# A change to a kernel

A Trainium2 kernel in Tile. Each change is traced through the code before it is run; then its result is given, and at the end why.

## The inputs

From the reference program:

~~~python
D_MODEL = 1024
BATCH = 1
SEQ = 512
DEPTH = 1
HEAD_DIM = 64
N_Q_HEADS = 8
N_KV_HEADS = 2
Q_GROUP = N_Q_HEADS // N_KV_HEADS
ATTN_WIDTH = N_Q_HEADS * HEAD_DIM
KV_WIDTH = N_KV_HEADS * HEAD_DIM
WINDOW = 128
ATTN_BLOCK = 128
ROPE_DIM = HEAD_DIM // 4
ROPE_THETA = 500000.0
N_G_HEADS = 8
G_HEAD_DIM = 64
GMLP_WIDTH = N_G_HEADS * G_HEAD_DIM
CHUNK = 128
MIX_WIDTH = ATTN_WIDTH + GMLP_WIDTH
IN_WIDTH = ATTN_WIDTH + 2 * KV_WIDTH + 2 * GMLP_WIDTH
SPLITS = (ATTN_WIDTH, ATTN_WIDTH + KV_WIDTH, ATTN_WIDTH + 2 * KV_WIDTH,
          ATTN_WIDTH + 2 * KV_WIDTH + GMLP_WIDTH)
N_EXPERTS = 32
TOP_K = 4
D_EXPERT = D_MODEL
SWIGLU_LIMIT = 7.0
SWIGLU_ALPHA = 1.702
EXPERT_BLOCK = 256
LN_EPS = 1e-5
DEEPNORM_ALPHA = (2.0 * DEPTH) ** 0.25
DEEPNORM_BETA = (8.0 * DEPTH) ** -0.25
kernel_name = "hybrid_swa_sink_gmlp_moe_deepnorm"
_first_inputs = setup_inputs
_narrow_inputs = setup_inputs
~~~

The reference program's inputs, by name, type and shape:

~~~text
x: float32 [1, 512, 1024]
positions: int32 [1, 512]
ln_in_g: float32 [1024]
ln_in_b: float32 [1024]
w_in: float32 [1, 1024, 1792]
b_in: float32 [1, 1792]
sinks: float32 [1, 8]
gn_g: float32 [1, 64]
gn_b: float32 [1, 64]
w_s: float32 [1, 8, 128, 128]
b_s: float32 [1, 8, 128]
w_out: float32 [1, 1024, 1024]
b_out: float32 [1, 1024]
ln1_g: float32 [1, 1024]
ln1_b: float32 [1, 1024]
w_router: float32 [1, 1024, 32]
b_router: float32 [1, 32]
w_gate_up: float32 [1, 32, 1024, 2048]
b_gate_up: float32 [1, 32, 2048]
w_down: float32 [1, 32, 1024, 1024]
b_down: float32 [1, 32, 1024]
ln2_g: float32 [1, 1024]
ln2_b: float32 [1, 1024]
~~~

## The kernel

This version passes the check below. Parts that the changes do not touch are left out, as marked.

~~~python
import math
from contextlib import ExitStack, contextmanager
import numpy as np
import concourse.bass as bass
import concourse.tile as tile
from concourse import mybir
from concourse._compat import with_exitstack
from concourse.masks import make_identity
F32 = mybir.dt.float32
F32R = mybir.dt.float32r
BF = mybir.dt.bfloat16
F16 = mybir.dt.float16
# ... lines 13 to 16 left out
OP = mybir.AluOpType
AX = mybir.AxisListType
PSUM = bass.MemoryType.PSUM
P = 128
D = 1024
S = 512
T = S // P
KT = D // P
# ... lines 25 to 28 left out
TOPK = 4
EPS = 1e-5
ALPHA = 2.0 ** 0.25
SEED = 1597463007.0 - 4194304.0
MAGIC = 12582912.0
NEG = -1e30
NRING_A = 3
NRING_B = 5
# ... lines 37 to 46 stand in the diff
GNM = [1, 0, 0, 0]
RES = [0, 2, 2, 5, 8]
LOOK = 4
AHEAD = 2
GRAB = [9, 6, 3, 3]
WARM = [6, 8]
INV_FREQ = [float(v) for v in np.float32(500000.0) ** (-np.arange(0, 16, 2, dtype=np.float32) / np.float32(16))]
def _bits(v, n):
    m, e = math.frexp(v)
    return math.ldexp(round(math.ldexp(m, n)), e - n)
PI2 = 2.0 * math.pi
C1 = 6.28125
C2 = _bits(PI2 - C1, 11)
C3 = PI2 - C1 - C2
R1 = math.remainder(4096.0, PI2)
R1H = _bits(R1, 11)
R1L = R1 - R1H
R2 = math.remainder(4194304.0, PI2)
# ... lines 65 to 71 stand in the diff
                      w_gu, b_gu, w_dn, b_dn, ln2_g, ln2_b, out, plan=PLAN):
    nc = tc.nc
    def rows(ap, n):
        return bass.AP(tensor=ap.tensor, offset=ap.offset, ap=[[0, P], [1, n]])
    const = ctx.enter_context(tc.tile_pool(name="const", bufs=1))
    ring = ctx.enter_context(tc.tile_pool(name="ring", bufs=NRING_A, reuse_waits="tile"))
    dram = ctx.enter_context(tc.tile_pool(name="dram", bufs=1, space=bass.MemoryType.DRAM))
    h1d = dram.tile([S, D], F32, name="h1d")
    keep = ctx.enter_context(tc.tile_pool(name="keep", bufs=1))
# ... lines 81 to 87 left out
    def ps_acc():
        return ps[0].tile([P, 2, 512], F32, name="acc", bufs=3)
    def ps_m():
        return ps[0].tile([P, 512], F32, name="misc", bufs=2)
    rings = [(ring, NRING_A)]
    turn = [0]
    def ring_tile(shape):
        if len(rings) == 1:
            return ring.tile(shape, F32, name="raw")
        i = turn[0]
        turn[0] = (i + 1) % sum(n for _, n in rings)
        for pool, n in rings:
            if i < n:
                return pool.tile(shape, F32, name="raw")
            i -= n
    def load_w(src):
        raw = ring_tile([P, 4, 512])
        nc.sync.dma_start(out=raw, in_=src)
        return raw
    last = {}
    @contextmanager
    def in_order():
        traced = nc.cur_bb.bb.instructions
        n = len(traced)
        yield
        for i in traced[n:]:
            if i.engine in last:
                tc.add_manual_dep(i, last[i.engine].name, mybir.DependencyInfo(
                    mybir.DependencyClass.NoSync, mybir.DependencyReason.DATA), reason="in_order")
            last[i.engine] = i
    def split_half(src, eng=None):
        hi = split.tile([P, 2, 512], F32R, name="hi")
        lo = split.tile([P, 2, 512], F32R, name="lo")
        nc.scalar.copy(out=hi, in_=src)
        (eng or nc.vector).tensor_sub(lo, src, hi)
        return hi, lo
    class Stream:
        def __init__(self):
            self.raw, self.parts, self.taken, self.done = [], {}, 0, 0
        def add(self, raw):
            self.raw.append(raw)
        def ahead(self, eng=None):
            raw = self.raw[self.done // 2]
            self.parts[self.done] = split_half(raw[:, 2 * (self.done % 2):2 * (self.done % 2) + 2], eng)
            self.done += 1
        def take(self, look=LOOK, eng=None):
            q = self.taken
            self.taken += 1
            while self.done <= q + look and self.done < 2 * len(self.raw):
                self.ahead(eng)
            return self.parts.pop(q)
    stream = Stream()
    def neg_rsqrt(pool, dst, src, shape, scale, tag, vec=None):
# ... lines 141 to 143 left out
        vec.tensor_scalar(a, src, scale / 2, EPS / 2, op0=OP.mult, op1=OP.add)
        vec.tensor_scalar(y.bitcast(I32), a.bitcast(I32), -0.5, SEED, op0=OP.mult, op1=OP.add)
# ... lines 146 to 162 left out
    nx, nl, ns = 2 * words.count("XX"), words.count("L") + words.count("N"), 2 * words.count("SS")
    assert words[0] == words[-1] == "N" and nx + nl + ns == E
    nxt = {"X": 1, "L": 1 + nx, "S": nx + nl}
    steps = []
    for i, w in enumerate(words):
        n = len(w)
        kind = "L" if w == "N" else w[0]
        if i:
            steps.append((w, list(range(nxt[kind], nxt[kind] + n))))
            nxt[kind] += n
        else:
            steps.append((w, [0]))
    def halved(i):
        return steps[i][0] == "L"
    def units(i):
        w, rs = steps[i]
        if w == "XX":
            return [(rs[0], 0, False), (rs[1], 0, False), (rs[0], P, True)]
        return [(rs[0], 0, w == "SS")]
    def parts(i, u):
        if u[2]:
# ... lines 184 to 190 stand in the diff
        r = steps[i][1][m]
        if i == 0:
            return 0
        if r not in regs:
            regs[r] = nc.sync.value_load(order[0:1, r:r + 1], min_val=0, max_val=E - 1)
        return regs[r]
    weights = []
    class Weights:
        def __init__(self, i, raw):
# ... lines 200 to 206 stand in the diff
        h = 2 - w.left
        w.left -= 1
        unused[0] += 1
        hi, lo = (msplit.tile([P, 2, 512], F32R, name=a) for a in ("hi", "lo"))
        nc.scalar.copy(out=hi, in_=w.raw[:, 2 * h:2 * h + 2])
        nc.vector.tensor_sub(lo, w.raw[:, 2 * h:2 * h + 2], hi)
        w.parts.append((hi, lo))
    def fetch(i, m, j):
# ... lines 215 to 224 stand in the diff
        weights.append(Weights(i, raw))
    def fetch_cols(i, m, c):
        raw = ring_tile([P, 4, 512])
        for j in range(2):
            src = dnv[0, bass.ds(expert(i, m), 1), 2 + j].rearrange("o p (q d) -> p (o q) d", q=2)
# ... lines 230 to 242 stand in the diff
            i, m, j = todo.pop(0)
            if i < NS - 1 or j < 10:
                fetch(i, m, j)
            else:
                fetch_cols(i, m, j - 10)
    def pick(ap, k):
        a = (k // 2) * 2 * P + k % 2
        return ap[:, a:a + 2 * P - 1:2]
    ident = const.tile([P, P], F32)
    make_identity(nc, ident)
    hn = keep.tile([P, T, D], F32, name="hn")
    with ExitStack() as pc:
        def rpool(stack, name, bufs):
            return stack.enter_context(tc.tile_pool(name=name, bufs=bufs, side="right", reuse_waits="tile"))
# ... lines 257 to 262 left out
        nc.gpsimd.tensor_copy(identr, ident)
# ... lines 264 to 269 left out
        nc.sync.dma_start(out=hn[:, 0], in_=xs[:, 0])
# ... lines 271 to 273 left out
        nc.sync.dma_start(out=hn[:, 1], in_=xs[:, 1])
        raws.append(load_w(win[:, 4:8, 0:512]))
        for t in (2, 3):
            nc.sync.dma_start(out=hn[:, t], in_=xs[:, t])
# ... lines 278 to 293 left out
        raw_kv = ring.tile([P, 4, 512], F32, name="raw")
        nc.sync.dma_start(out=raw_kv.rearrange("p a b -> p (a b)").rearrange("p (k n) -> p k n", n=256),
                          in_=win[:, :, 512:768])
        raws.append(raw_kv)
# ... lines 298 to 309 left out
        for dst, src in ((sink_t, rows(sinks, NQ)), (bst, b_sT), (gng, rows(gn_g, HD)), (gnb, rows(gn_b, HD)), (wst, w_sT)):
            nc.sync.dma_start(out=dst, in_=src)
# ... lines 312 to 322 left out
        for raw in raws:
            stream.add(raw)
        gbp = ps_m()
        nc.tensor.transpose(gbp[:, 0:16], gbt, ident[0:16, 0:16])
        gb = pst.tile([P, 2, KT], F32, name="gb")
        nc.vector.tensor_copy(gb.rearrange("p a k -> p (a k)"), gbp[:, 0:16])
        tT = pw.tile([P, 2, KT, S], F32R, name="tT")
        def split_T(src_p, k):
            nc.scalar.copy(out=tT[:, 0, k], in_=src_p)
            nc.vector.tensor_sub(tT[:, 1, k], src_p, tT[:, 0, k])
        def three(o, t, k, hi, lo, first, last):
            a = tT[:, 0, k, t * P:(t + 1) * P]
            b = tT[:, 1, k, t * P:(t + 1) * P]
            nc.tensor.matmul(o, lhsT=a, rhs=hi, start=first, stop=False)
            nc.tensor.matmul(o, lhsT=a, rhs=lo, start=False, stop=False)
            nc.tensor.matmul(o, lhsT=b, rhs=hi, start=False, stop=last)
        st = {}
        def bn(t, j):
            if t not in st:
                st[t] = wk.tile([P, 2, 6], F32, name="st%d" % t, bufs=1)
            nc.vector.bn_stats(st[t][:, j], hn[:, t, j * 512:(j + 1) * 512])
        def norm_in(ts):
            mv = wk.tile([P, len(ts), 2], F32, name="mv%d" % len(ts))
            for j, t in enumerate(ts):
                nc.vector.bn_aggr(mv[:, j], st[t])
            r, b = finish(wk, mv, len(ts))
            for j, t in enumerate(ts):
                nc.vector.tensor_scalar(hn[:, t], hn[:, t], r[:, j:j + 1], b[:, j:j + 1], op0=OP.mult, op1=OP.add)
        def turn_in(ts, q, eng):
            n = len(ts)
            kn = 4 // n
            cols = slice(ts[0] * P, (ts[0] + n) * P)
# ... lines 355 to 506 left out
        def gating():
            for c, dst in ((512, gv), (0, gu)):
                acc = [ps_one() for _ in range(T)]
# ... lines 510 to 520 left out
            acc = [ps_one() for _ in range(T)]
# ... lines 522 to 530 left out
        first = []
# ... lines 532 to 540 left out
        def turn_out(t, k0):
            src = gu if k0 else qk
# ... lines 543 to 545 left out
            pv = pt.rearrange("p (k q) -> p k q", k=4)
# ... lines 547 to 584 left out
        A = {}
# ... lines 586 to 763 left out
        rt = ctx.enter_context(tc.tile_pool(name="rt", bufs=1, reuse_waits="tile"))
# ... lines 765 to 778 left out
        nc.scalar.copy(out=wrh[:, :, 0], in_=wr)
        nc.gpsimd.tensor_sub(wrh[:, :, 1], wr, wrh[:, :, 0])
        E2 = 2 * E
# ... lines 782 to 795 left out
        before = rt.tile([P, P], BF, name="before")
# ... lines 797 to 830 left out
        bt = rt.tile([P, D], F32R, name="bt")
# ... lines 832 to 854 left out
        Q, L = {}, {}
# ... lines 856 to 861 left out
        def add(t, c):
            if t not in Q:
                Q[t] = wk2.tile([P, 4], F32, name="q1")
            h = hn[:, t, c * 512:(c + 1) * 512]
            a = L[t] if c else first[0][t]
            nc.vector.scalar_tensor_tensor(h, a, 1.0, h, op0=OP.mult, op1=OP.add, accum_out=Q[t][:, c:c + 1])
        def center(t):
            q = Q[t]
            nc.vector.tensor_scalar(q[:, 2:3], q[:, 0:1], q[:, 1:2], -1.0 / D, op0=OP.add, op1=OP.mult)
            hT = L[t, "h"] = wk2.tile([P, KT, 2, P], F32R, name="hT", bufs=1)
            nc.scalar.activation(hT.rearrange("p k a q -> p (k a q)")[:, 0:D], hn[:, t], AF.Square, bias=q[:, 2:3], scale=1.0, accum_out=q[:, 3:4])
            gm = L[t, "g"] = wk2.tile([P, D], F32, name="gm", bufs=2)
            for c in range(2):
                cs = slice(c * 512, c * 512 + 512)
                nc.vector.scalar_tensor_tensor(gm[:, cs], hn[:, t, cs], q[:, 2:3], l1[0][:, cs], op0=OP.add, op1=OP.mult)
# ... lines 877 to 879 left out
        def turn_h(t):
            hT = L[t, "h"]
            for c in range(2):
                pt = ps_m()
                for j in range(4):
                    k = c * 4 + j
                    nc.tensor.transpose(pt[:, j * P:(j + 1) * P], L[t, "g"][:, k * P:(k + 1) * P], ident)
                pv = pt.rearrange("p (k q) -> p k q", k=4)
                ks = slice(c * 4, c * 4 + 4)
                nc.scalar.copy(out=hT[:, ks, 0], in_=pv)
                nc.vector.tensor_sub(hT[:, ks, 1], pv, hT[:, ks, 0])
        def logits(t):
            hT, pl = L[t, "h"], L[t]
            for k in range(KT):
                nc.tensor.matmul(pl[0:2 * E, 0:2 * P], lhsT=wrh[:, k].rearrange("p a e -> p (a e)"), rhs=hT[:, k],
                                 start=k == 0, stop=k == KT - 1)
            lt = wk.tile([2 * E, 2 * P], F32, name="lt")
            nc.scalar.copy(out=lt, in_=pl[0:2 * E, 0:2 * P])
            L[t, "t"] = lt
        def gather_logits(t):
            lt = L[t, "t"]
            pl = L[t, "l"] = ps_m()
            for j in range(2):
                nc.tensor.matmul(pl[:, 0:E], lhsT=lt[:, j * P:(j + 1) * P], rhs=two, start=j == 0, stop=j == 1)
        def scaled(t):
            r, g = Q[t][:, 3:4], L[t, "g"]
            if t < T - 1:
                nc.scalar.activation(hn[:, t], g, AF.Copy, scale=r)
                nc.gpsimd.tensor_add(hn[:, t], hn[:, t], l1[1])
            else:
                for c in range(2):
                    cs = slice(c * 512, (c + 1) * 512)
                    nc.vector.scalar_tensor_tensor(hn[:, t, cs], g[:, cs], r, l1[1][:, cs], op0=OP.mult, op1=OP.add)
        def store(t):
            nc.scalar.dma_start(out=h1d[t * P:(t + 1) * P, :], in_=hn[:, t])
        def route(t):
            lg = wk.tile([P, E], F32, name="lg")
            nc.vector.scalar_tensor_tensor(lg, L[t, "l"][:, 0:E], Q[t][:, 3:4], brt, op0=OP.mult, op1=OP.add)
            L[t, "lg"] = lg
        def first_hit(t):
            lg = L[t, "lg"]
# ... lines 921 to 927 left out
            nc.vector.scalar_tensor_tensor(v0[:, t:t + 1], o, 1.0, hitb, op0=OP.add, op1=OP.mult)
            nc.vector.tensor_scalar(oh0[:, t], slot1[:, 0:P], v0[:, t:t + 1], None, op0=OP.is_equal)
        def pick4(t):
            lg = L[t, "lg"]
# ... lines 932 to 936 left out
            nc.scalar.activation(tk[:, 1], m8[:, 0:4], AF.Exp, bias=tk[:, 2, 0:1], scale=1.0,
# ... lines 938 to 945 left out
            L[t, "k"] = tk, eq
        def gates(t):
            tk, eq = L[t, "k"]
# ... lines 949 to 954 left out
        def places(t):
            if not pp:
                pq.append(ps_pair("accD"))
                pp.append(pq[0][:, 0])
# ... lines 959 to 963 left out
        oh0 = rt.tile([P, T, P], F32, name="oh")
        v0 = rt.tile([P, T], F32, name="v0")
        xp = []
        def place0(t):
            nc.vector.scalar_tensor_tensor(v0[:, t:t + 1], pp[0][:, t * E:t * E + 1], 1.0, M2[:, t, 0:1],
                                           op0=OP.add, op1=OP.mult)
            nc.vector.tensor_scalar(oh0[:, t], slot1[:, 0:P], v0[:, t:t + 1], None, op0=OP.is_equal)
        def warm(n):
            o = ps_one() if n else None
            for _ in range(n):
                nc.tensor.matmul(o, lhsT=oneb, rhs=oneb[:, None, :].to_broadcast([P, 4, P]), start=True, stop=True)
# ... lines 975 to 981 stand in the diff
            for _ in range(n):
                grab(*grabbed.pop(0))
        rb = router_bias()
        for _ in range(FETCH):
            fetch_next()
        with in_order():
            for t in range(T):
                for k in range(4, KT):
                    out_half(t, k, sp2)
                add(t, 0)
# ... lines 992 to 1004 left out
                if t == 0:
                    next(rb)
                second(t, range(3, 5))
                if t == 0:
                    next(rb)
# ... lines 1010 to 1016 left out
                if t == 0:
                    next(rb)
                second(t, range(7, 8))
                add(t, 1)
# ... lines 1021 to 1024 left out
                if t == 0:
                    nc.scalar.copy(out=bt, in_=braw)
                    for j in (1, 3):
                        nc.gpsimd.tensor_sub(bt[j * E:(j + 1) * E], braw[j * E:(j + 1) * E], bt[j * E:(j + 1) * E])
# ... lines 1029 to 1046 left out
    mw = late.enter_context(tc.tile_pool(name="mw", bufs=2, reuse_waits="tile"))
    moe = late.enter_context(tc.tile_pool(name="moe", bufs=1, reuse_waits="tile"))
    XT, XG, SL, YH = {}, {}, {}, {}
    u0 = (0, 0, False)
    tab = mw.tile([P, T, 4, E], F32R, name="hT", bufs=HTB)
# ... lines 1052 to 1057 left out
    if NRING_C:
        rings.append((late.enter_context(tc.tile_pool(name="ringc", bufs=NRING_C, reuse_waits="tile")), NRING_C))
    turn[0] = FETCH
    for _ in range(10 - FETCH):
        fetch_next()
    def routing():
        M4 = mw.tile([P, T, 4, E], BF, name="sh", bufs=1)
        nc.vector.tensor_copy(M4, M2[:, :, None, :].to_broadcast([P, T, 4, E]))
        pc_ = ps_m()
# ... lines 1067 to 1069 left out
        pr_ = ps_m()
# ... lines 1071 to 1074 left out
        nc.vector.scalar_tensor_tensor(cc[:, 1:2], cc[:, 0:1], float(E), tmpc[:, 2:3], op0=OP.mult, op1=OP.add)
        rowk = mw.tile([P, E], F32, name="capr", bufs=1)
        nc.vector.scalar_tensor_tensor(rowk, pr_[:, 0:E], float(E), base, op0=OP.mult, op1=OP.add)
# ... lines 1078 to 1083 left out
        po_ = ps_m()
# ... lines 1085 to 1087 left out
    groups = [u for i in range(NS) for u in units(i)]
    step_of = {u: i for i in range(NS) for u in units(i)}
    def prep_t(u):
        both = u != u0 and halved(step_of[u])
        xT = [mw.tile([P, KT, P], F32R if both else F32, name="xT", bufs=XTB) for _ in range(1 + both)]
        XT[u] = xT
        xg = None if u == u0 else XG.pop(u)
        for c in range(2):
            if u == u0:
                pt = xp[c]
# ... lines 1098 to 1104 stand in the diff
            if both:
                nc.vector.tensor_sub(xT[1][:, ks], pv, xT[0][:, ks])
            yield
    def drain(g):
        for _ in g:
            pass
    with in_order():
        place_own(T - 1)
        drain(prep_t(u0))
        routing()
        while len(weights) < NRING_A + NRING_B + NRING_C:
            fetch_next()
        pv = pp[0][:, 0:T * E].rearrange("p (t e) -> p t e", e=E)
        nc.vector.scalar_tensor_tensor(tab[:, :, 3], pv, 1.0, M2, op0=OP.add, op1=OP.mult)
# ... lines 1119 to 1126 left out
    ps_m()
    trt = mw.tile([P, S], F32R, name="sh", bufs=1)
    def tables():
        pg = ps_m()
        for t in range(T):
            nc.tensor.transpose(pg[:, t * P:(t + 1) * P], tabf[:, t].rearrange("p a e -> p (a e)"), ident)
        nc.vector.tensor_copy(trt, pg)
        yield
        pg = ps_m()
# ... lines 1136 to 1138 left out
        pv = pg[:, 0:3 * T * E].rearrange("p (t j e) -> p j t e", j=3, t=T)
        nc.vector.tensor_copy(vpos, pv[:, 2])
        for j in range(2):
            nc.vector.tensor_copy(aux[:, :, :, 1 + j], pv[:, j])
        yield
        capr = mw.tile([P, E], F32, name="capr", bufs=1)
# ... lines 1145 to 1148 left out
        gover = mw.tile([P, T, E], F32, name="hT", bufs=HTB)
        nc.vector.tensor_tensor(gover, vpos, capr[:, None, :].to_broadcast([P, T, E]), op=OP.is_gt)
        ovs = mw.tile([P, E], F32, name="capr2", bufs=1)
        nc.vector.reduce_sum(ovs, gover.rearrange("p t e -> p e t"), axis=AX.X)
        pg = ps_m()
        nc.tensor.matmul(pg[0:1, 0:E], lhsT=onec, rhs=ovs, start=True, stop=True)
        nc.vector.tensor_copy(over[:, 0:E], pg[0:1, 0:E])
        ovt = mw.tile([1, 1], F32, name="ovt", bufs=1)
# ... lines 1157 to 1163 left out
    def residual():
        braw = mw.tile([3 * E, D], F32, name="sg")
        for j in range(3):
            nc.sync.dma_start(out=braw[j * E:(j + 1) * E], in_=b_dn[0])
        bdn = mw.tile([3 * E, D], F32R, name="y")
        nc.scalar.copy(out=bdn, in_=braw)
        nc.vector.tensor_sub(bdn[E:E2], braw[E:E2], bdn[E:E2])
        for t in range(T):
            for c in range(2):
                pg = ps_m()
                nc.tensor.matmul(pg, lhsT=trt[0:3 * E, t * P:(t + 1) * P], rhs=bdn[:, c * 512:(c + 1) * 512],
                                 start=True, stop=True)
                h = hn[:, t, c * 512:(c + 1) * 512]
                nc.vector.scalar_tensor_tensor(h, h, ALPHA, pg, op0=OP.mult, op1=OP.add)
                yield
    def prep(u):
# ... lines 1180 to 1187 left out
        pa = ps_m()
# ... lines 1189 to 1193 left out
        sl = mw.tile([P, 4], F32, name="sl", bufs=6 + AHEAD)
        idx = mw.tile([P, 1], I32, name="idx", bufs=AHEAD + 1)
        for q in range(P // wq):
            h = slice(q * wq, q * wq + wq)
# ... lines 1198 to 1201 left out
        xg = mw.tile([P, D], F32, name="xg", bufs=AHEAD)
        nc.gpsimd.indirect_dma_start(out=xg, out_offset=None, in_=h1d,
                                     in_offset=bass.IndirectOffsetOnAxis(ap=idx[:, :1], axis=0))
        XG[u] = xg
        yield
    def scatter(u):
        sh = mw.tile([P, S], F32R, name="sh", bufs=1)
        nc.vector.tensor_scalar(sh, itok, SL[u][:, 0:1], None, op0=OP.is_equal)
        y = YH[u]
        for t in range(T):
            for c in range(2):
                pt = ps_m()
                for a in range(2):
                    nc.tensor.matmul(pt, lhsT=sh[:, t * P:(t + 1) * P], rhs=y[:, a, c], start=a == 0, stop=a == 1)
                h = hn[:, t, c * 512:(c + 1) * 512]
                nc.vector.tensor_add(h, h, pt)
# ... lines 1218 to 1241 stand in the diff
                nc.tensor.matmul(outs[g], lhsT=lhs[0], rhs=hi[:, g], start=first, stop=False)
                nc.tensor.matmul(outs[g], lhsT=lhs[0], rhs=lo[:, g], start=False, stop=False)
            for g in range(2):
                nc.tensor.matmul(outs[g], lhsT=lhs[1], rhs=hi[:, g], start=False, stop=last)
        else:
            for g in range(2):
                for m, cs in parts(i, u):
                    nc.tensor.matmul(outs[g][cs], lhsT=lhs[0][:, cs], rhs=ws[m].raw[:, 2 * q + g], start=first, stop=last)
    def slots0():
        pa0 = ps_m()
        for t in range(T):
            nc.tensor.matmul(pa0[:, 0:2], lhsT=oh0[:, t], rhs=aux0[:, t], start=t == 0, stop=t == T - 1)
        SL[u0] = mw.tile([P, 4], F32, name="sl", bufs=6 + AHEAD)
        nc.vector.tensor_copy(SL[u0][:, 0:2], pa0[:, 0:2])
        yield
    side += [[slots0(), 2], [tables(), 0], [residual(), 0]]
    state = {}
    def begin(i):
        us = units(i)
        sels = []
        for r, off, pair in us:
            sel = mw.tile([P, P], F32R, name="sel", bufs=4)
            if pair:
                for q in range(2):
                    nc.vector.tensor_copy(sel[:, q * 64:q * 64 + 64], perm[:, r + q:r + q + 1].to_broadcast([P, 64]))
            else:
                nc.vector.tensor_copy(sel, perm[:, r:r + 1].to_broadcast([P, P]))
            sels.append(sel)
        state[i] = dict(us=us, sels=sels, pend=[], hT={}, dn=None)
    def load_group(u):
        n = groups.index(u)
        if u not in XG:
            yield from prep(u)
            yield 6
        yield from prep_t(u)
        for v in groups[n + 1:n + 1 + AHEAD]:
            if v not in SL:
                yield from prep(v)
# ... lines 1280 to 1304 stand in the diff
            fetch_next()
            ws.append(weights.pop(0))
        return ws
    def ready(i, ws, q):
        if halved(i):
            if len(ws[0].parts) <= q:
                split_next(ws[0])
            unused[0] -= 1
        room = NSPLIT_M - halved(i)
# ... lines 1314 to 1346 stand in the diff
                st["dn"].append(ps_acc())
        for k in range(half * 4, half * 4 + 4):
            if k % 2 == 0:
                ws = take(i)
# ... lines 1351 to 1358 stand in the diff
            ent = scat.pop(0)
            if ent in side:
                side.remove(ent)
                drain(ent[0])
    def output(u, a, y, c):
        gcol = SL[u][:, 1:2]
        nc.scalar.activation(y[:, 0, c], a, AF.Copy, scale=gcol)
        yield
        nc.vector.scalar_tensor_tensor(y[:, 1, c], a, gcol, y[:, 0, c], op0=OP.mult, op1=OP.subtract)
    def y_tile(u):
        settle(1)
        YH[u] = mw.tile([P, 2, 2, 512], F32R, name="y")
# ... lines 1371 to 1380 stand in the diff
        nc.sync.dma_start(out=gb2[:, 0], in_=rows(ln2_g, D))
        nc.sync.dma_start(out=gb2[:, 1], in_=rows(ln2_b, D))
        nc.gpsimd.tensor_scalar(gb2[:, 0], gb2[:, 0], -1.0, None, op0=OP.mult)
        return gb2
    HALVES = [slice(0, 512), slice(512, D)]
    def half_stats(w, t, c, junk):
        nc.vector.tensor_scalar(w[:, 1, c, t:t + 1], w[:, 0, c, t:t + 1], -2.0 / D, None, op0=OP.mult)
        nc.scalar.activation(junk, hn[:, t, HALVES[c]], AF.Square, bias=w[:, 1, c, t:t + 1], scale=1.0,
                             accum_out=w[:, 2, c, t:t + 1])
    def row_stats(w, ts, v):
# ... lines 1391 to 1403 left out
        v.tensor_scalar(a, a, 0.5 / D, EPS / 2, op0=OP.mult, op1=OP.add)
        yield
        v.tensor_scalar(y.bitcast(I32), a.bitcast(I32), -0.5, SEED, op0=OP.mult, op1=OP.add)
        yield
        for it in range(3):
# ... lines 1409 to 1412 left out
            if v is nc.vector:
# ... lines 1414 to 1418 left out
    def early_stats(w):
        drain(row_stats(w, slice(0, 2), nc.gpsimd))
        nc.gpsimd.tensor_mul(w[:, 1, 0, 0:2], w[:, 3, 0, 0:2], w[:, 3, 1, 0:2])
    def norm_out(w, gb2, left):
        zs = [ring.tile([P, 4, 512], F32, name="raw") for _ in range(2)]
# ... lines 1424 to 1426 left out
        def some(n):
            for _ in range(n):
                next(left, None)
        def store(t, c):
            nc.sync.dma_start(out=ov[:, t, c], in_=z[t][:, c])
        def first(t, c):
            nc.vector.scalar_tensor_tensor(z[t][:, c], hn[:, t, c], m[:, t:t + 1], gb2[:, 0, c], op0=OP.add, op1=OP.mult)
        def second(t, c):
            nc.vector.scalar_tensor_tensor(z[t][:, c], z[t][:, c], r[:, t:t + 1], gb2[:, 1, c], op0=OP.mult, op1=OP.add)
            store(t, c)
        def scaled(t, c):
            nc.scalar.activation(z[t][:, c], hn[:, t, c], AF.Identity, scale=r[:, t:t + 1], bias=nr[:, t:t + 1])
        some(2)
        first(1, lo)
        first(2, lo)
        some(2)
        first(2, hi)
        some(3)
        scaled(0, slice(0, D))
# ... lines 1446 to 1451 left out
        first(3, lo)
        some(3)
        first(3, hi)
# ... lines 1455 to 1459 left out
        store(0, lo)
        nc.vector.tensor_add(z[0][:, hi], z[0][:, hi], gb2[:, 1, hi])
        store(0, hi)
        second(3, lo)
        second(3, hi)
        store(1, hi)
    def ending():
# ... lines 1467 to 1474 stand in the diff
        nc.vector.tensor_scalar(sh, itok, SL[u][:, 0:1], None, op0=OP.is_equal)
        acc, y = st["dn"], y_tile(u)
        w = mw.tile([P, E], F32, name="capr", bufs=1).rearrange("p (a c t) -> p a c t", c=2, t=T)
        junk = ps_acc()[:, 0]
        def place(t, c):
            pt = ps_m()
            for j in range(2):
                nc.tensor.matmul(pt, lhsT=sh[:, t * P:(t + 1) * P], rhs=y[:, j, c], start=j == 0, stop=j == 1)
            h = hn[:, t, c * 512:(c + 1) * 512]
            nc.vector.scalar_tensor_tensor(h, pt, 1.0, h, op0=OP.mult, op1=OP.add, accum_out=w[:, 0, c, t:t + 1])
        for c in range(2):
            ws = take(i)
            for k in range(4, KT):
                for m, cs in parts(i, u):
                    nc.tensor.matmul(acc[c][cs, c], lhsT=st["hT"][u, 1][0][:, k % 4, cs], rhs=ws[m].raw[:, k - 4],
                                     start=False, stop=k == KT - 1)
        outs = [output(u, acc[c][:, c:c + 1], y, slice(c, c + 1)) for c in range(2)]
        with in_order():
            drain(outs[0])
            next(outs[1])
            blocks = [(t, c) for c in range(2) for t in range(T)]
            for q, (t, c) in enumerate(blocks):
                place(t, c)
                if q == 1:
                    drain(outs[1])
                if q:
                    half_stats(w, *blocks[q - 1], junk)
                if q == 6:
# ... lines 1503 to 1526 stand in the diff
    with tc.If(some > 0), ExitStack() as po:
        ob = po.enter_context(tc.tile_pool(name="ob", bufs=1))
        ow = po.enter_context(tc.tile_pool(name="ow", bufs=2))
        xa = ob.tile([P, 2, KT, S], F32R, name="xa")
        ha = ob.tile([P, 2, KT, S], F32R, name="ha")
        for t in range(T):
            xt = ow.tile([P, D], F32, name="xt")
            nc.sync.dma_start(out=xt, in_=h1d[t * P:(t + 1) * P, :])
            for k in range(KT):
                pt = ps_m()
                nc.tensor.transpose(pt[:, 0:P], xt[:, k * P:(k + 1) * P], ident)
                nc.vector.tensor_copy(xa[:, 0, k, t * P:(t + 1) * P], pt[:, 0:P])
                nc.vector.tensor_sub(xa[:, 1, k, t * P:(t + 1) * P], pt[:, 0:P], xa[:, 0, k, t * P:(t + 1) * P])
        gun = w_gu.rearrange("o e (k p) (g c j) -> o e k p g c j", p=P, g=2, c=4)
        dnn = w_dn.rearrange("o e (k p) (c j) -> o e k p c j", p=P, c=2)
        with tc.For_i(0, E, 1) as rv:
            more = nc.values_load(over[0:1, bass.ds(rv, 1)], min_val=0, max_val=S)
            with tc.If(more > 0):
# ... lines 1545 to 1547 left out
                def dense(src, c, k, raw_src, accs):
                    raw = ow.tile([P, 512], F32, name="raw2")
                    nc.sync.dma_start(out=raw.rearrange("p (g j) -> p g j", j=raw_src.shape[-1]), in_=raw_src)
                    hi = ow.tile([P, 512], F32R, name="hi2")
                    lo = ow.tile([P, 512], F32R, name="lo2")
                    nc.scalar.copy(out=hi, in_=raw)
                    nc.vector.tensor_sub(lo, raw, hi)
                    for t in range(T):
                        o = accs[t // 2][:, t % 2]
                        a, b = (src[:, j, k, t * P:(t + 1) * P] for j in range(2))
                        nc.tensor.matmul(o, lhsT=a, rhs=hi, start=k == 0, stop=False)
                        nc.tensor.matmul(o, lhsT=a, rhs=lo, start=False, stop=False)
                        nc.tensor.matmul(o, lhsT=b, rhs=hi, start=False, stop=k == KT - 1)
                for c in range(4):
# ... lines 1562 to 1564 left out
                    accs = [ps_acc(), ps_acc()]
                    for k in range(KT):
                        dense(xa, c, k, gun[0, bass.ds(ev, 1), k, :, :, c].rearrange("o p g j -> p (o g) j"), accs)
                    for t in range(T):
                        g = ow.tile([P, 2, 256], F32, name="g2")
                        nc.vector.tensor_add(g, accs[t // 2][:, t % 2].rearrange("p (g j) -> p g j", g=2), br)
                        nc.vector.tensor_scalar(g[:, 0], g[:, 0], 7.0, None, op0=OP.min)
                        nc.scalar.activation(g[:, 0], g[:, 0], AF.Gelu_apprx_sigmoid)
                        nc.vector.tensor_scalar(g[:, 1], g[:, 1], 7.0, -7.0, op0=OP.min, op1=OP.max)
                        nc.vector.scalar_tensor_tensor(g[:, 1], g[:, 1], 1.0, g[:, 0], op0=OP.add, op1=OP.mult)
                        pt = ps_m()
                        for j in range(2):
                            nc.tensor.transpose(pt[:, j * P:(j + 1) * P], g[:, 1, j * P:(j + 1) * P], ident)
                        pv = pt[:, 0:256].rearrange("p (k q) -> p k q", k=2)
                        ks, ts = slice(2 * c, 2 * c + 2), slice(t * P, (t + 1) * P)
                        nc.scalar.copy(out=ha[:, 0, ks, ts], in_=pv)
                        nc.vector.tensor_sub(ha[:, 1, ks, ts], pv, ha[:, 0, ks, ts])
                for c in range(2):
                    accs = [ps_acc(), ps_acc()]
                    for k in range(KT):
                        dense(ha, c, k, dnn[0, bass.ds(ev, 1), k, :, c].rearrange("o p j -> p o j"), accs)
                    for t in range(T):
                        h = hn[:, t, c * 512:(c + 1) * 512]
                        nc.vector.scalar_tensor_tensor(h, accs[t // 2][:, t % 2], gcol[:, t:t + 1], h,
                                                       op0=OP.mult, op1=OP.add)
        w = ob.tile([P, 4, 2, T], F32, name="w")
        for c in range(2):
            nc.vector.reduce_sum(w[:, 0, c], hn[:, :, c * 512:(c + 1) * 512], axis=AX.X)
# ... lines 1593 to 1595 left out
        norm_out(w, norm_params(), row_stats(w, slice(2, 4), nc.vector))
_OUT = (1, 512, 1024)
def _layout(i):
    i = {k: np.asarray(v) for k, v in i.items()}
    a = {
        "x": i["x"], "pos": i["positions"].reshape(T, P).T,
        "gb_in": np.concatenate([i["ln_in_g"].reshape(KT, P), i["ln_in_b"].reshape(KT, P)]),
# ... lines 1603 to 1605 left out
        "w_router": i["w_router"], "b_router": i["b_router"], "w_gu": i["w_gate_up"], "b_gu": i["b_gate_up"],
# ... lines 1607 to 1609 left out
def kernel(**inputs):
    import concourse.bacc as _bacc
    from concourse.bass_utils import run_bass_kernel_spmd as _run
    nc = _bacc.Bacc("TRN2", target_bir_lowering=False, num_devices=1)
    arrays, args = {}, []
    for name, a in _layout(inputs).items():
        arrays[f"in_{name}_dram"] = a
        args.append(nc.dram_tensor(f"in_{name}_dram", a.shape, mybir.dt.from_np(a.dtype), kind="ExternalInput").ap())
    args.append(nc.dram_tensor("out_0_dram", _OUT, F32, kind="ExternalOutput").ap())
# ... lines 1619 to 1622 left out
~~~

## The check

Each version is built for the chip and then run in the instruction-level simulator with its race detector on. The run must end, and the outputs must be finite and agree with the reference within bounds. A version can fail by a data race, a semaphore race, a deadlock, NaN or inf, wrong values, a read of memory that it has not written, or a refusal by the build. The simulator fills memory that was never written with NaN and refuses most reads of bytes that still belong to an earlier tile. Tile gives a tile its slot at its first write; tiles of one tag take their slots in the order in which the code first writes them, while other ready work may be reordered; a deadlock over slots is found when the kernel is built.

## Change 1, to the kernel above

~~~diff
--- before.py
+++ after.py
@@ -37,10 +37,10 @@
 NRING_C = 2
 FETCH = 8
 XTB = 5
-HTB = 3
+HTB = 4
 NSPLIT = 6
 NSPLIT_M = 4
-LAG = 4
+NEAR = 3
 FILL1 = [1, 4, 2, 3, 3, 3, 4, 1, 6]
 FILL2 = [6, 4, 4, 6, 10, 3, 3, 6, 2]
 GN = [4, 4, 4, 5]
@@ -65,7 +65,7 @@
 R2H = _bits(R2, 11)
 R2L = R2 - R2H
 PIF = 3.1415925
-PLAN = "N XX L SS L SS L L SS L SS L L SS L SS L L SS L L SS N"
+PLAN = "N SS XX SS L SS L SS L SS L SS L SS L SS L SS L SS N"
 @with_exitstack
 def kernel_body(ctx: ExitStack, tc: tile.TileContext, x, pos, gb_in, w_in, b_in, sinks,
                       gn_g, gn_b, w_sT, b_sT, w_out, b_out, ln1_g, ln1_b, w_router, b_router,
@@ -184,7 +184,8 @@
             return [(0, slice(0, 64)), (1, slice(64, P))]
         return [(steps[i][1].index(u[0]), slice(0, P))]
     order = keep.tile([1, E], I32, name="order")
-    guv = w_gu.rearrange("o e (k p q) (g c j) -> o e k p q c g j", p=P, q=2, g=2, c=2)
+    guw = w_gu.rearrange("o e (k p) n -> o e k p n", p=P)
+    guv = w_gu.rearrange("o e (k q p) (g c j) -> o e k q p c g j", p=P, q=2, g=2, c=2)
     dnv = w_dn.rearrange("o e (k p q) d -> o e k p (q d)", p=P, q=2)
     regs = {}
     def expert(i, m):
@@ -200,7 +201,7 @@
             self.raw, self.left, self.parts = raw, 2 * halved(i), []
     unused = [0]
     def split_ahead(n):
-        for w in weights[:max(0, len(weights) - LAG)]:
+        for w in weights[:NEAR]:
             while w.left and unused[0] < n:
                 split_next(w)
     def split_next(w):
@@ -215,10 +216,14 @@
         e = expert(i, m)
         raw = ring_tile([P, 4, 512])
         sel = e if i == 0 else bass.ds(e, 1)
-        if j < 8:
+        if j < 8 and steps[i][0] != "XX":
+            src = guw[0, e, j] if i == 0 else guw[0, sel, j].rearrange("o p n -> p (o n)")
+            nc.sync.dma_start(out=raw.rearrange("p a b -> p (a b)"), in_=src)
+        elif j < 8:
             c, k = divmod(j, 4)
-            src = guv[0, e, k, :, :, c] if i == 0 else guv[0, sel, k, :, :, c].rearrange("o p q g j -> p (o q) g j")
-            nc.sync.dma_start(out=raw.rearrange("p (q g) j -> p q g j", g=2), in_=src)
+            for q in range(2):
+                nc.sync.dma_start(out=raw[:, 2 * q:2 * q + 2],
+                                  in_=guv[0, sel, k, q, :, c].rearrange("o p g j -> p (o g) j"))
         else:
             src = dnv[0, e, j - 8] if i == 0 else dnv[0, sel, j - 8].rearrange("o p n -> p (o n)")
             nc.sync.dma_start(out=raw.rearrange("p a b -> p (a b)"), in_=src)
@@ -230,13 +235,18 @@
             nc.sync.dma_start(out=raw[:, 2 * j:2 * j + 2], in_=src[:, :, c * 512:(c + 1) * 512])
         weights.append(Weights(i, raw))
     NS = len(steps)
-    seq = []
-    for i in range(NS):
-        alone = "XX" in (steps[i][0], steps[i - 1][0])
-        d1 = [(i - 1, "D1")] if i else []
-        seq += (d1 + [(i, "A")] if alone else [(i, "A")] + d1) + [(i, "B"), (i, "D0")]
-    seq.append((NS - 1, "D1"))
-    span = {"A": range(0, 4), "B": range(4, 8), "D0": range(8, 10), "D1": range(10, 12)}
+    seq = [(0, "U")]
+    for i in range(1, NS):
+        down = [(i - 1, "D0"), (i - 1, "D1")]
+        up = [(i, "A"), (i, "B"), (i, "D0"), (i, "D1")] if steps[i][0] == "XX" else [(i, "U")]
+        if steps[i - 1][0] == "XX":
+            seq += up
+        elif steps[i][0] == "XX":
+            seq += down + up
+        else:
+            seq += up + down
+    seq += [(NS - 1, "D0"), (NS - 1, "D1")]
+    span = {"U": range(0, 8), "A": range(0, 4), "B": range(4, 8), "D0": range(8, 10), "D1": range(10, 12)}
     todo = [(i, m, j) for i, ph in seq for j in span[ph] for m in range(len(steps[i][1]))]
     def fetch_next():
         if todo:
@@ -975,7 +985,7 @@
         def grab(t, k):
             if not xp:
                 xp.extend([ps_one(), ps_one()])
-            nc.tensor.matmul(xp[k // 4][:, k % 4 * P:(k % 4 + 1) * P], lhsT=pick(hn[:, t], k), rhs=oh0[:, t],
+            nc.tensor.matmul(xp[k // 4][:, k % 4 * P:(k % 4 + 1) * P], lhsT=hn[:, t, k * P:(k + 1) * P], rhs=oh0[:, t],
                              start=t == 0 and k % 4 == 0, stop=t == T - 1 and k % 4 == 3)
         grabbed = [(t, k) for t in range(T) for k in range(KT)]
         def grabs(n):
@@ -1098,7 +1108,7 @@
             else:
                 pt = ps_m()
                 for j in range(4):
-                    nc.tensor.transpose(pt[:, j * P:(j + 1) * P], pick(xg, c * 4 + j), ident)
+                    nc.tensor.transpose(pt[:, j * P:(j + 1) * P], xg[:, (c * 4 + j) * P:(c * 4 + j + 1) * P], ident)
             pv = pt.rearrange("p (k s) -> p k s", k=4)
             ks = slice(4 * c, 4 * c + 4)
             nc.scalar.copy(out=xT[0][:, ks], in_=pv)
@@ -1218,24 +1228,32 @@
                 yield
     side = []
     clock = [0]
-    def pump():
-        clock[0] += 1
-        for ent in side:
+    urgent = []
+    def pump(n=1):
+        for _ in range(n):
+            clock[0] += 1
+            while urgent and next(urgent[0], urgent) is urgent:
+                urgent.pop(0)
+            if not urgent:
+                pump_side()
+    def pump_side():
+        for ent in list(side):
             if ent[1] <= clock[0]:
                 try:
                     ent[1] = clock[0] + (next(ent[0]) or 0)
+                    return
                 except StopIteration:
                     side.remove(ent)
-                    return pump()
-                return
+    def flush():
+        while urgent:
+            drain(urgent.pop(0))
     def drain_all():
         while side:
             drain(side.pop(0)[0])
     def chain(gs):
         for g in gs:
             yield from g
-    def products(i, u, outs, lhs, k, ws, first, last):
-        q = k % 2
+    def products(i, u, outs, lhs, q, ws, first, last):
         if halved(i):
             hi, lo = ws[0].parts[q]
             for g in range(2):
@@ -1280,25 +1298,28 @@
     def plan_prep(i):
         if i + 1 < NS:
             side.insert(2 if i == 0 else 0, [chain([load_group(u) for u in units(i + 1)]), 0])
-    def swiglu(i, accs, c):
+    def swiglu(i, u, acc, c):
         st = state[i]
-        for u, acc in zip(st["us"], accs):
-            g = mw.tile([P, 2, 512], F32, name="sg")
-            nc.vector.tensor_scalar(g[:, 0], acc[:, 0], 7.0, None, op0=OP.min)
-            nc.scalar.activation(g[:, 0], g[:, 0], AF.Gelu_apprx_sigmoid)
-            nc.vector.tensor_scalar(g[:, 1], acc[:, 1], 7.0, -7.0, op0=OP.min, op1=OP.max)
-            nc.vector.scalar_tensor_tensor(g[:, 1], g[:, 1], 1.0, g[:, 0], op0=OP.add, op1=OP.mult)
-            def tr(u=u, g=g):
-                pt = ps_m()
-                for j in range(4):
-                    nc.tensor.transpose(pt[:, j * P:(j + 1) * P], pick(g[:, 1], j), ident)
-                both = halved(i)
-                hT = st["hT"][u, c] = [mw.tile([P, 4, P], F32R if both else F32, name="hT", bufs=HTB) for _ in range(1 + both)]
-                pv = pt.rearrange("p (k s) -> p k s", k=4)
-                nc.scalar.copy(out=hT[0], in_=pv)
-                if both:
-                    nc.vector.tensor_sub(hT[1], pv, hT[0])
-            st["pend"].append(tr)
+        if len(st["pend"]) > 1:
+            turn_act(i)
+        g = mw.tile([P, 2, 512], F32, name="sg")
+        nc.vector.tensor_scalar(g[:, 0], acc[:, 0], 7.0, None, op0=OP.min)
+        nc.scalar.activation(g[:, 0], g[:, 0], AF.Gelu_apprx_sigmoid)
+        yield
+        nc.vector.tensor_scalar(g[:, 1], acc[:, 1], 7.0, -7.0, op0=OP.min, op1=OP.max)
+        nc.vector.scalar_tensor_tensor(g[:, 1], g[:, 1], 1.0, g[:, 0], op0=OP.add, op1=OP.mult)
+        def tr():
+            pt = ps_m()
+            for j in range(4):
+                nc.tensor.transpose(pt[:, j * P:(j + 1) * P], pick(g[:, 1], j), ident)
+            both = halved(i)
+            hT = st["hT"][u, c] = [mw.tile([P, 4, P], F32R if both else F32, name="hT", bufs=HTB) for _ in range(1 + both)]
+            pv = pt.rearrange("p (k s) -> p k s", k=4)
+            nc.scalar.copy(out=hT[0], in_=pv)
+            if both:
+                nc.vector.tensor_sub(hT[1], pv, hT[0])
+        st["pend"].append(tr)
+        yield
     def take(i):
         ws = []
         for _ in steps[i][1]:
@@ -1314,33 +1335,53 @@
         while ws[0].left and unused[0] < room:
             split_next(ws[0])
         split_ahead(room)
-    def phase_up(i, c):
+    def bias(sel, a, c):
+        for g in range(2):
+            nc.tensor.matmul(a[:, g], lhsT=sel[g * E2:(g + 1) * E2],
+                             rhs=bt[g * E2:(g + 1) * E2, c * 512:(c + 1) * 512], start=True, stop=False)
+    def turn_act(i):
+        st = state.get(i)
+        if st and st["pend"]:
+            st["pend"].pop(0)()
+            return True
+    def phase_up(i):
         st = state[i]
+        u = st["us"][0]
+        flush_up()
+        accs = [ps_acc(), ps_acc()]
+        for c in range(2):
+            bias(st["sels"][0], accs[c], c)
+        for k in range(KT):
+            ws = take(i)
+            for h in range(2):
+                ready(i, ws, h)
+                products(i, u, [accs[0][:, h], accs[1][:, h]], [x[:, k] for x in XT[u]], h, ws, False, k == KT - 1)
+            if not (k > 1 and turn_act(i - 1)):
+                pump(1 if halved(i) else 2)
+        urgent.extend(swiglu(i, u, accs[c], c) for c in range(2))
+    def flush_up():
+        flush()
+    def phase_half(i, c):
+        st = state[i]
+        flush()
         accs = [ps_acc() for _ in st["us"]]
         for a, sel in zip(accs, st["sels"]):
-            for g in range(2):
-                nc.tensor.matmul(a[:, g], lhsT=sel[g * E2:(g + 1) * E2],
-                                 rhs=bt[g * E2:(g + 1) * E2, c * 512:(c + 1) * 512], start=True, stop=False)
-        waiting = st if c else state.get(i - 1, {"pend": []})
+            bias(sel, a, c)
         for k in range(KT):
             if k % 2 == 0:
                 ws = take(i)
             ready(i, ws, k % 2)
             for u, a in zip(st["us"], accs):
-                products(i, u, [a[:, 0], a[:, 1]], [x[:, k] for x in XT[u]], k, ws, False, k == KT - 1)
-            if k >= 3 and waiting["pend"]:
-                waiting["pend"].pop(0)()
-            else:
-                pump()
-            if len(scat) > 1 and scat[0] in side:
-                pump()
-        while waiting["pend"]:
-            waiting["pend"].pop(0)()
-        swiglu(i, accs, c)
+                products(i, u, [a[:, 0], a[:, 1]], [x[:, k] for x in XT[u]], k % 2, ws, False, k == KT - 1)
+            if not (c and k > 3 and turn_act(i)):
+                pump(2)
+        urgent.extend(swiglu(i, u, a, c) for u, a in zip(st["us"], accs))
     def phase_down(i, half):
         st = state[i]
-        while half and st["pend"]:
-            st["pend"].pop(0)()
+        if half == 0:
+            flush()
+        while (half or len(st["hT"]) < len(st["us"]) or steps[i][0] != "XX") and turn_act(i):
+            pass
         if half == 0:
             st["dn"] = [ps_acc() for _ in st["us"]]
             if i == NS - 1:
@@ -1351,8 +1392,14 @@
             ready(i, ws, k % 2)
             for u, a in zip(st["us"], st["dn"]):
                 b = st["dn"][1] if i == NS - 1 else a
-                products(i, u, [a[:, 0], b[:, 1]], [h[:, k % 4] for h in st["hT"][u, k // 4]], k, ws, k == 0, k == KT - 1)
-            pump()
+                products(i, u, [a[:, 0], b[:, 1]], [h[:, k % 4] for h in st["hT"][u, k // 4]], k % 2, ws, k == 0, k == KT - 1)
+            if not (half and k > 4 and direct(i + 1) and turn_act(i + 1)):
+                if halved(i):
+                    pump()
+                elif k % 2:
+                    pump(2)
+    def direct(i):
+        return i < NS and (i == NS - 1 or steps[i + 1][0] == "XX") and steps[i][0] != "XX"
     scat = []
     def settle(left=0):
         while len(scat) > left:
@@ -1371,10 +1418,12 @@
         return YH[u]
     def outputs(i):
         for u, a in zip(state[i]["us"], state[i]["dn"]):
-            drain(output(u, a, y_tile(u), slice(0, 2)))
+            y = y_tile(u)
+            for c in range(2):
+                yield from output(u, a[:, c:c + 1], y, slice(c, c + 1))
+                yield
             scat.append([scatter(u), 0])
             side.append(scat[-1])
-        state.pop(i - 1, None)
     ov = out.rearrange("o (t p) d -> p (o t) d", p=P)
     def norm_params():
         gb2 = ring.tile([P, 4, 512], F32, name="raw").rearrange("p a b -> p (a b)").rearrange("p (a d) -> p a d", d=D)
@@ -1467,8 +1516,6 @@
         i = NS - 1
         st = state[i]
         u = st["us"][0]
-        while st["pend"]:
-            st["pend"].pop(0)()
         drain_all()
         gb2 = norm_params()
         sh = mw.tile([P, S], F32R, name="sh", bufs=1)
@@ -1503,24 +1550,28 @@
                     early_stats(w)
             half_stats(w, *blocks[-1], junk)
             norm_out(w, gb2, row_stats(w, slice(2, 4), nc.vector))
-    for i, ph in seq:
-        if ph == "A":
-            begin(i)
-            plan_prep(i)
-        if i == NS - 1 and ph == "D1":
-            ending()
-            break
-        if ph in ("A", "B"):
-            phase_up(i, int(ph == "B"))
-        else:
-            phase_down(i, int(ph == "D1"))
-        if ph == "D0":
-            left = [e for e in side if e not in scat]
-            for ent in left:
-                side.remove(ent)
-                drain(ent[0])
-        if ph == "D1":
-            outputs(i)
+    with in_order():
+        for i, ph in seq:
+            if ph in ("U", "A"):
+                begin(i)
+                plan_prep(i)
+            if i == NS - 1 and ph == "D1":
+                break
+            if ph == "U":
+                phase_up(i)
+            elif ph in ("A", "B"):
+                phase_half(i, int(ph == "B"))
+            else:
+                phase_down(i, int(ph == "D1"))
+            if ph in ("U", "B"):
+                for ent in [e for e in side if e not in scat]:
+                    side.remove(ent)
+                    drain(ent[0])
+            if ph == "D1":
+                urgent.append(outputs(i))
+                state.pop(i - 1, None)
+        flush()
+    ending()
     late.close()
     rings[:] = [(ring, NRING_A)]
     some = nc.values_load(over[0:1, E:E + 1], min_val=0, max_val=S * TOPK)
~~~

### Trace

1. The hunks, in the diff's order.
 - `HTB` 3 to 4 (tag `hT`); `LAG` gone, `NEAR = 3`.
 - `PLAN` reordered, so every step's kind and rank changes.
 - `guw` added; `guv` regrouped from `(k p q)` to `(k q p)`.
 - `split_ahead` covers `weights[:NEAR]`.
 - `fetch` loads a whole row block for `j < 8` except for `XX`, which gets two DMAs per tile.
 - `seq` and `span` gain a phase `U` of 8 tiles, and `down(i-1)` follows `up(i)`.
 - `grab` and `prep_t` drop `pick` for contiguous 128-column slices.
 - `pump`, `urgent`, `flush` rewritten; `products` takes `q`.
 - `swiglu` and `outputs` become generators; `phase_up` and `phase_half` split apart; `phase_down` edited.
 - `ending` drops its own transposes; the main loop goes inside `in_order`.

2. Plan size. The old string has one `XX`, 12 `L`, 8 `SS` and two `N`: 2 + 14 + 16 = 32, so E = 32. The new string has the form N SS XX, then pairs `SS L`, then SS N. With p pairs the assert needs 2 + (p + 2) + 2(p + 2) = 32, so p = 8 and 21 steps. This is taken as met.

3. Do weight layout and xT agree? `guw` gives raw[p, g*1024 + c*512 + j], so the 512-blocks are 2g + c. `phase_up` passes `[accs[0][:, h], accs[1][:, h]]` with q = h. `products` pairs `raw[:, 2 * q + g]` with `outs[g]`, so block 2h + c lands in `accs[c][:, h]`, h being gate or up. For `XX`, tile k and half q hold rows (2k + q)*128 + p, and `products` uses k % 2 with `x[:, k]`. Both need xT chunk k as columns k*128 to k*128 + 127, which `grab` and `prep_t` now give. The down path keeps `(k p q)` and `pick(g[:, 1], j)`. The layouts agree.

4. PSUM accumulators: three `acc` slots of two banks. `phase_up` flushes before taking two, so the previous `swiglu` reads are already traced. A third slot covers `dn`, and `phase_half` takes three after its flush. Each bank's group opens with the bias matmul, `start=True`, over all 128 partitions. Closed.

5. Tag `sg`, two slots. Can three `g` tiles be live? `swiglu` runs `if len(st["pend"]) > 1: turn_act(i)` before a third. In XX phase B, the flush leaves u1 and u2 pending, and k = 4, 5 turn them. `residual`'s `braw` shares the tag, but the pumps in U0 trace it before `swiglu(0)` writes a `g`. Closed.

6. Tag `hT`, four slots. XX needs six tiles: three for c = 0, a fourth at D0's flush (u0, c = 1). The loop in D0 then stops because `len(st["hT"])` is 4, not below 3. D1 turns the last two after D0 has read the c = 0 tiles. At D1(19), k = 6, the fourth tile of step 20 may wait for the k = 7 matmuls of step 19. Those need no later DVE result, since step 19 is SS and unsplit. No cycle.

7. `sl` has 8 slots. By the end of step 2 groups 0 to 7 have been given a tile, so at most 8 can be live. Group 8 is prepared in U3, whose flush of `outputs(2)` settles the scatters of groups 0 to 2 first. `xT` peaks at 4 of 5. `settle(1)` holds `y` at 2. Closed.

8. Does `in_order` with the ring form a cycle? In the unsplit steps `take` traces `fetch_next()` before the matmuls that free the reused slot, so SP waits for later PE work. Those matmuls use weights fetched earlier, and nothing they need follows on SP. For the last D0, `weights[:3]` may split a `fetch_cols` tile that is fully loaded; the result is merely unused. Closed.

9. The early fetches, by hand. `for _ in range(FETCH): fetch_next()` takes 8, and after `turn[0] = FETCH` comes `for _ in range(10 - FETCH): fetch_next()`, two more. Before the change, `todo` began with step 0's A (4), B (4) and D0 (2): ten tiles, all with i = 0, and `expert` returns 0 at once. No read of `order` occurred among them.

10. Now `seq = [(0, "U")]`, and for i = 1 (`SS` after `N`) the last branch runs, `seq += up + down`. So `todo` is (0, 0, 0..7), then (1, 0, 0), (1, 1, 0). The ninth fetch calls `expert(1, 0)`. Here r is `nxt["S"]` = nx + nl = 2 + 10 = 12, not in `regs`, so `nc.sync.value_load(order[0:1, r:r + 1], ...)` is traced there. The tenth does the same for r = 13.

11. Who writes `order` before that? The tile is only declared by `keep.tile([1, E], I32, name="order")`. It holds experts by rank. The ranking belongs to `routing()`: its counts in `pc_`, the key `cc[:, 1:2]`, the row `rowk`, and `po_` after lines 1078 to 1083. `routing` is defined after the two fetches and called later still, in the block with `place_own(T - 1)`. The statement writing `order` is in left-out lines, but it needs those keys, so it cannot stand before the call on the printed dataflow. Dependencies follow trace order, so the two `value_load`s wait for no write.

12. Can a later line repair it? `regs[r]` caches the value, so both step-1 experts keep it for all their tiles. The loop `while len(weights) < NRING_A + NRING_B + NRING_C` after `routing()` is too late, since ten are already queued. The registers come from bytes that nothing has written.

13. Weighing. Layout, slots and banks close. The one fault is the two early reads of `order`, met on every schedule before any expert work. The forecast is a read of never-written memory. A refusal at build for the tile without a slot, or wrong experts, is the nearest alternative, and the unseen write of `order` is the remaining doubt.

Verdict before the run: it reads memory that it has not written, or goes out of bounds (chance of passing: 23 in 100).

### Result

The version read memory that it had not written, or went out of bounds.

~~~text
RuntimeError: Attempt to read data for sbuf tensor order_70 (id: 6) accessed memory that's uninitialized
~~~

## Trying a fix

Steps 9 to 12 found this fault: the uninitialized `order_70` is `order`, read by the `value_load`s in the two early `range(10 - FETCH)` fetches. A repair can delay them until ranking; the existing `while` after `routing()` already refills to ten, in unchanged queue order.

~~~diff
--- before.py
+++ after.py
@@ -1069,6 +1069,4 @@
         rings.append((late.enter_context(tc.tile_pool(name="ringc", bufs=NRING_C, reuse_waits="tile")), NRING_C))
     turn[0] = FETCH
-    for _ in range(10 - FETCH):
-        fetch_next()
     def routing():
         M4 = mw.tile([P, T, 4, E], BF, name="sh", bufs=1)
~~~

The eight `FETCH` tiles are exactly step 0's `U`, so none reads `order`. The two tiles of step 1 are then fetched by the `while`, from `turn[0]` at 8, into the two `ringc` slots. The write of `order` likely stands in the left-out end of `routing()`; if it comes later, the same message returns. Other risks are slot or ordering cycles in the long `in_order` block that the first fault hid. The counts for `acc`, `hT` and `sl` appear to close. Chance of passing: 73 in 100.

The patched version passed the check.

The pass confirms that these two loads were the fault: they are now traced in the `while` after `routing()`, so the patch cures it and keeps the change whole. That the write of `order` precedes this loop was a guess at left-out lines, which the run bears out. Given up is the issue of two loads ahead of `routing()`. The try's words that the first fault hid slot cycles go too far: a deadlock over slots is found when the kernel is built, and the failing version had been built before the simulator stopped it. The patched version was not run on a chip.

## Why change 1 failed

The rule comes from the code and the message: a read traced before its write does not wait for that write. In the original kernel the first ten tiles were step 0's A, B and D0, for which `expert` returns 0 and never reaches `value_load`; that protected the same calls. On a chip stale bytes would choose the experts, and `regs` keeps them: by the code, harm.

The trace in hindsight. Steps 9 to 12 decided it and hold. Step 11 rested on left-out lines for the write of `order`; the message settles that no write preceded the early loads, and the patched version's pass that one precedes the refill.

Step 6 is false in "the fourth tile of step 20": step 20 is `N`, so `halved` is false and it makes two `hT` tiles. Step 8 is false in "may split a `fetch_cols` tile": `self.left` is `2 * halved(i)`, 0 for `N`, so none is split. Step 1 is false in "every step's kind and rank changes": step 0 stays `N` with rank 0, and step 3 is `SS` in both plans. Step 1 is also too wide in "`down(i-1)` follows `up(i)`": before the `XX` step the code has `down + up`, and the `XX` step's own D0 and D1 come before the next `U`. Step 4 is too wide in "Each bank's group opens with the bias matmul": that holds for the up phases, while `phase_down` opens the `dn` groups with its own first product, at `k == 0`.

The failing version was built before it ran, and the build found no deadlock over slots; the error then stopped the run, so what steps 4 to 8 say beyond that was left untested. The patched version keeps those lines and passes, so no second fault showed under the check; that does not prove each argument.

To carry over. When a reordered schedule feeds a prefetch, count the prefetches issued before the table they index is written, and check that each of them falls on an entry that needs no table read.
